# A change to a kernel

A Trainium2 kernel in raw Bass. Each change is traced through the code before it is run; then its result is given, and at the end why.

## The inputs

From the reference program:

~~~python
D_MODEL = 1024
BATCH = 1
SEQ = 512
DEPTH = 1
N_HEADS = 8
HEAD_DIM = 64
V_DIM = 2 * HEAD_DIM
QK_WIDTH = N_HEADS * 2 * HEAD_DIM
ATTN_WIDTH = N_HEADS * V_DIM
Q_BLOCK = 128
SSM_WIDTH = D_MODEL // 2
SSM_GROUP = 16
SSM_GROUPS = SSM_WIDTH // SSM_GROUP
SSM_STATE = 64
DT_MIN = 1e-3
DT_MAX = 1e-1
D_FF = 4 * D_MODEL
N_BUCKETS = 32
MAX_DISTANCE = 128
EPS = 1e-6
IN_WIDTH = 2 * QK_WIDTH + ATTN_WIDTH + SSM_WIDTH + 2 * D_MODEL
SPLITS = [QK_WIDTH, 2 * QK_WIDTH, 2 * QK_WIDTH + ATTN_WIDTH,
          2 * QK_WIDTH + ATTN_WIDTH + SSM_WIDTH,
          2 * QK_WIDTH + ATTN_WIDTH + SSM_WIDTH + D_MODEL]
kernel_name = 'hybrid_diffattn_s5_gated_block'
~~~

The reference program's inputs, by name, type and shape:

~~~text
x: float32 [1, 512, 1024]
g_mix: float32 [1, 1024]
w_in: float32 [1, 1024, 5632]
lambda_q1: float32 [1, 64]
lambda_k1: float32 [1, 64]
lambda_q2: float32 [1, 64]
lambda_k2: float32 [1, 64]
subln_g: float32 [1, 128]
rel_bias: float32 [32, 8]
ssm_a_re: float32 [1, 32, 64]
ssm_a_im: float32 [1, 32, 64]
ssm_log_dt: float32 [1, 32]
ssm_b_re: float32 [1, 32, 64, 16]
ssm_b_im: float32 [1, 32, 64, 16]
ssm_c_re: float32 [1, 32, 16, 64]
ssm_c_im: float32 [1, 32, 16, 64]
ssm_d: float32 [1, 512]
w_glu: float32 [1, 512, 2048]
w_out: float32 [1, 1024, 1024]
g_mlp: float32 [1, 1024]
w1: float32 [1, 1024, 4096]
w2: float32 [1, 4096, 1024]
g_final: float32 [1024]
~~~

## The kernel

This version passes the check below. Parts that the changes do not touch are left out, as marked.

~~~python
import math
from contextlib import ExitStack
import numpy as np
import concourse.bass as bass
from concourse import mybir
from concourse.alu_op_type import AluOpType as ALU
ACT = mybir.ActivationFunctionType
F32 = mybir.dt.float32
F32R = mybir.dt.float32r
P = 128
SEQ, D_MODEL = 512, 1024
N_HEADS, HEAD_DIM, V_DIM = 8, 64, 128
# ... lines 13 to 49 left out
def build(nc, x, g_mix, w_in, lambda_q1, lambda_k1, lambda_q2, lambda_k2, subln_g, rel_bias,
# ... lines 51 to 77 left out
    S = sb("S", [P, 2, PAIRS, CHUNKS])
# ... lines 79 to 160 left out
    ps = ctx.enter_context(nc.psum_tensor("ps", [P, 8, 512], F32))
# ... lines 162 to 197 left out
    qk_copied = sem("qk_copied"); qk_lo_done = sem("qk_lo_done")
    score_ready = sem("score_ready"); first_map = sem("first_map"); score_read = sem("score_read"); nmax_ready = sem("nmax_ready")
    exp_done = sem("exp_done"); att_step = sem("att_step"); wT_ready = sem("wT_ready")
    wT_copied = sem("wT_copied"); pv_done = sem("pv_done"); o_squared = sem("o_squared")
    o_gated = sem("o_gated"); rsub_step = sem("rsub_step"); mixed_done = sem("mixed_done")
    f_relu = sem("f_relu"); f_hi_done = sem("f_hi_done")
    f_sq = sem("f_sq"); f_lo_done = sem("f_lo_done"); out_ready = sem("out_ready"); gained = sem("gained")
    row2_ready = sem("row2_ready"); out_ready_hi = sem("out_ready_hi"); row2_gained = sem("row2_gained")
    row3_middle = sem("row3_middle"); row3_sides = sem("row3_sides")
    block = ctx.enter_context(nc.Block())
    def col_unit(w, c0):
        return w[:, c0:c0 + P].rearrange("(k p) n -> p k n", p=P)
    def row_unit(w, r0, c0):
        return w[r0:r0 + 2 * P, c0:c0 + 512].rearrange("(k p) n -> p k n", p=P)
    def unit_source(u):
        if u < U_V:
            return row_unit(w_in, 256 * u, COL_U)
        if u < U_GA:
            return row_unit(w_in, 256 * ((u - U_V) % 4), COL_V + 512 * ((u - U_V) // 4))
        if u < U_QK:
            return row_unit(w_in, 256 * ((u - U_GA) % 4), COL_GA + 512 * ((u - U_GA) // 4))
        if u < U_GS:
            return col_unit(w_in, ((u - U_QK) % 2) * COL_K + P * ((u - U_QK) // 2))
        if u < U_GLU:
            return row_unit(w_in, 256 * ((u - U_GS) % 4), COL_GS + 512 * ((u - U_GS) // 4))
        if u < U_OUT:
            c = (u - U_GLU) // 2
            return row_unit(w_glu, 256 * ((u - U_GLU) % 2), (1 - c % 2) * D_MODEL + 512 * (c // 2))
        if u < U_MLP:
            return row_unit(w_out, 256 * ((u - U_OUT) % 4), 512 * ((u - U_OUT) // 4))
    NATS = 3 * 12
    def up_source(c, n):
        c0 = 1024 * c + P * n
        return w1[:, c0:c0 + P].rearrange("(k p) n -> p k n", p=P)
    def down_source(c, m):
        x, y = ((0, 0), (0, 1), (1, 1), (1, 0))[m // 2]
        r0 = 1024 * c + 512 * (m % 2)
        rows = w2[r0:r0 + 512, 512 * y:512 * y + 512].rearrange("(k x p) n -> x p k n", x=2, p=P)
        return rows[x]
    def raw_slot(m):
        return raw[:, m, :] if m < RING else raw2[:, m - RING, :]
    def raw_pair(m):
        return raw[:, 2 * m:2 * m + 2, :] if m < 2 else raw2[:, 2 * m - 4:2 * m - 2, :]
    B11, B12, B22, B21 = (raw_pair(m) for m in range(4))
    def raw_landed(eng, c, m, down):
        if m < RING:
            eng.wait_ge(raw_in[m], 16 * (U_MLP // RING + 2 * c + down + 1))
        else:
            eng.wait_ge(raw2_in[m - RING], 16 * (2 * c + down + 1))
    def up_unit(c, n):
        return U_MLP + STEPS * c + n
    def turn_of(c, j):
        return 7 - j if c == LAST_FF and j in (3, 4) else j
    def product_unit(c, j, i):
        return U_MLP + STEPS * c + UPS + 2 * turn_of(c, j) + i
    def product_raw(j, i):
        return (raw_slot(i), raw_slot(6 + i), raw_slot(i), T1_w[:, i, :], raw_slot(2 + i), raw_slot(4 + i),
                raw_slot(6 + i))[j]
    def up_bank(c, n):
        return (6, 7, 0, 1, 6, 7, 6, 7)[n] if c == 0 else 6 + n % 2
    def product_bank(c, j, t):
        if c == LAST_FF and j >= 5:
            return 2 * (j - 5) + t
        return (0, 6, 2, 6, 4, 6, 6)[j] + t
    def product_done(eng, c, j, t):
        if t == 0:
            eng.wait_ge(nat_ready, NATS + PRODUCTS * c + turn_of(c, j) + 1)
        else:
            eng.wait_ge(unit_used, product_unit(c, j, 1) + 1)
    def last_unit(c):
        if c < 2:
            return U_V + 4 * c + 3
        if c < 4:
            return U_GA + 4 * (c - 2) + 3
        if c < 6:
            return U_GS + 4 * (c - 4) + 3
        if c < 10:
            return U_GLU + 2 * (c - 6) + 1
        return U_OUT + 4 * (c - 10) + 3
    def qk_bank(v):
        if v == 1:
            return B_SCORE
# ... lines 280 to 288 stand in the diff
        return ps[:, bank, c0:c0 + P * (i + 1)]
    def paired(n):
        return n < TOK * (N_HEADS - 1)
    def turned_bank(n):
        return B_QK if paired(n) and n % TOK == TOK - 1 else B_WT
    def scores_needed(n):
        return TOK * (n // TOK) + (1, 4, 4, 4)[n % TOK]
    def gate_bank(c, t):
        return (B_QK, B_GATE)[t % 2] if c == 4 else t
    def ut_bank(n):
        return (6, 7, 4, 5)[n]
    def turn_y_bank(k):
        return (5, 6, 7, 4)[k]
    def turn_bank(g, k):
        if g == 2 and k >= 4:
            return k - 4
        return B_T + k % 4
    B_COLS, B_FREE = 7, 6
    def x_turned(p, k):
        return ps[:, k % 4, 256 * (k // 4):256 * (k // 4) + 256]
    def pair_cols(p):
        return slice(256 * p, 256 * p + 256)
    def h_count(g, k):
        return KT * (g + 1) + k + 1 if g else k + 1
    def wait_rows(eng, c, t):
        if t < TOK - 1:
            eng.wait_ge(nat_ready, (TOK - 1) * c + t + 1)
        else:
            eng.wait_ge(unit_used, last_unit(c) + 1)
    @block.sync
    def _(sp):
        def load_x(t):
            sp.dma_start(mixA[:, t, :], x[0, P * t:P * t + P, :]).then_inc(x_in[t], 16)
        def load_raw(u):
            if u >= RING:
                sp.wait_ge(w_lo_done, u - RING + 1)
            dst = raw[:, u % RING, :]
            src = unit_source(u)
            sp.dma_start(dst.rearrange("p (k n) -> p k n", k=src.shape[1]), src).then_inc(raw_in[u % RING], 16)
        def load_bias(h):
            if h >= 2:
                sp.wait_ge(score_read, 2 * TOK * (h - 1))
            else:
                sp.wait_ge(taps_mm, 1)
                sp.wait_ge(frow_done, 16)
            for p0 in range(0, P, SKEW):
                src = bass.AP(frow_dram.tensor, h * SKEW * BIAS_W + P - 1 - p0, [[BIAS_W - 1, SKEW], [1, SEQ]])
                sp.dma_start(bias[p0:p0 + SKEW, h % 2, :], src).then_inc(bias_in[h % 2], 16)
        for p in range(2):
            load_x(2 * p)
            load_x(2 * p + 1)
            load_raw(2 * p)
            load_raw(2 * p + 1)
        for src, dst in ((ssm_log_dt[0].rearrange("(i two) -> i two", two=2), dtt[:, 0, :]),
                         (ssm_a_re[0].rearrange("(i two) s -> i (two s)", two=2), prm[:, 0, :]),
                         (ssm_a_im[0].rearrange("(i two) s -> i (two s)", two=2), prm[:, 1, :])):
            sp.dma_start(dst, src).then_inc(prm_in, 16)
        for src, dst in ((bass.AP(subln_g.tensor, 0, [[0, P], [1, V_DIM]]), gsub[:, :]),
                         (bass.AP(lambda_q1.tensor, 0, [[0, P], [1, HEAD_DIM]]), lamv[:, 0, 0, :]),
                         (bass.AP(lambda_k1.tensor, 0, [[0, P], [1, HEAD_DIM]]), lamv[:, 0, 1, :]),
                         (bass.AP(lambda_q2.tensor, 0, [[0, P], [1, HEAD_DIM]]), lamv[:, 1, 0, :]),
                         (bass.AP(lambda_k2.tensor, 0, [[0, P], [1, HEAD_DIM]]), lamv[:, 1, 1, :]),
                         (rel_bias, rb[:, :]), (onehot, oneh[:, :]),
                         (ssm_b_re[0].rearrange("(i two) s h -> (two s) i h", two=2), b_nat[:, 0, :, :]),
                         (ssm_b_im[0].rearrange("(i two) s h -> (two s) i h", two=2), b_nat[:, 1, :, :]),
                         (ssm_c_re[0].rearrange("(t g) h s -> (g h) t s", g=8), c_nat[:, 0, :, 0, :]),
                         (ssm_c_re[0].rearrange("(t g) h s -> (g h) t s", g=8), c_nat[:, 0, :, 1, :]),
                         (ssm_c_im[0].rearrange("(t g) h s -> (g h) t s", g=8), c_nat[:, 1, :, 0, :]),
                         (ssm_c_im[0].rearrange("(t g) h s -> (g h) t s", g=8), c_nat[:, 1, :, 1, :])):
            sp.dma_start(dst, src).then_inc(consts_in, 16)
        def load_u():
            sp.wait_ge(u_stored, 16)
            for g2 in range(2):
                src = bass.AP(u_dram.tensor, 256 * g2, [[CHUNK * SSM_WIDTH, CHUNKS], [SSM_WIDTH, CHUNK], [1, 256]])
                dst = u_nat[64 * g2:64 * g2 + 64, :, :, :].rearrange("p t i h -> p t (i h)")
                sp.dma_start(dst, src).then_inc(u_loaded, 16)
        def store_taps():
            sp.wait_ge(taps_set, 2 * UT)
            sp.dma_start(taps_dram.rearrange("(b p) n -> p b n", p=P), taps[:, :, :]).then_inc(taps_stored, 16)
        def load_toep():
# ... lines 369 to 516 left out
    def _(act):
# ... lines 518 to 880 left out
        for c0, done in ((512, row3_middle), (768, row3_sides)):
            part = x2[:, TOK - 1, c0:c0 + 256]
            nc.scalar.activation(part, part, ACT.Identity, scale=rstd[:, 2, TOK - 1:TOK]).then_inc(done, 1)
    @block.vector
    def _(dve):
# ... lines 886 to 1491 left out
        for c0, done in ((256, row3_middle), (0, row3_sides)):
            part = x2[:, TOK - 1, c0:c0 + 256]
            STT(out=part, in0=part, scalar=rstd[:, 2, TOK - 1:TOK], in1=gfin[:, c0:c0 + 256],
                op0=ALU.mult, op1=ALU.mult).then_inc(done, 1)
    @block.tensor
    def _(pe):
# ... lines 1498 to 1667 left out
            pe.wait_ge(taps_set, 1)
            for ri in range(2):
                for i in range(PAIRS):
                    for g2 in range(2):
                        half = slice(64 * g2, 64 * g2 + 64)
                        mm = nc.tensor.matmul(ps[half, B_S + 2 * ri + i // 8, 64 * (i % 8):64 * (i % 8) + 64],
                                              BT[:, i, ri, half], UTc[:, i, half], start=True, stop=True,
                                              tile_position=(0, 64 * g2))
                mm.then_inc(drive_mm, 1)
        def readouts(b):
            if b == 0:
                pe.wait_ge(S_turned, 64)
                pe.wait_ge(CL_kept, 2)
                pe.wait_ge(CL_crossed, 32)
                pe.wait_ge(toep_in, 16 * CHUNK)
            pe.wait_ge(score_read, 2 * TOK * (b + 1))
            for i in range(4 * b, 4 * b + 4):
                for g2 in range(2):
                    half = slice(64 * g2, 64 * g2 + 64)
                    nc.tensor.matmul(ps[half, B_Y, P * (i % 4):P * (i % 4) + P], UTc[:, i, half],
                                     toep[:, 2 * i + g2, :], start=True, stop=False, tile_position=(0, 64 * g2))
                for g2 in range(2):
                    half = slice(64 * g2, 64 * g2 + 64)
                    mm = nc.tensor.matmul(ps[half, B_Y, P * (i % 4):P * (i % 4) + P], Sx[:, g2, i, :],
                                          CLx[:, g2, i, :], start=False, stop=True, tile_position=(0, 64 * g2))
            mm.then_inc(y_mm, 1)
        def turn_y():
            pe.wait_ge(y_ordered, TOK)
            pe.wait_ge(y_copied, UT)
            for k in range(UT):
                if turn_y_bank(k) in (B_QK, B_GATE):
                    pe.wait_ge(nat_copied, 5 * TOK)
                else:
                    pe.wait_ge(score_read, 2 * BLOCKS)
                for t in range(TOK):
                    rows = y_rows[:, t, 4 * k:4 * k + 4, :, :].rearrange("p i g h -> p (i g h)")
                    mm = nc.tensor.transpose(ps[:, turn_y_bank(k), P * t:P * t + P], rows, ident[:, :])
                mm.then_inc(y_turned, 1)
        for u in range(U_V, U_QK):
            row_unit_mm(u, (u - U_V) // 4, (u - U_V) % 4, 4, hT_hi, hT_lo, None, 0)
            if u == U_V:
                turn_prm()
                bias_row()
            if u == U_V + 1:
                turn_c()
            if u == U_V + 3:
                turn_u()
            if u == U_BT:
                turn_bl(0)
            if u == U_BT + 1:
                turn_bl(1)
            if u == U_TAPS:
                kernel_taps()
            if u == U_DRIVE:
                drive()
        def qk_part(v, ks):
            u = U_QK + v
            if ks[0] == 0:
                pe.wait_ge(w_lo_done, u + 1)
                if v == 1:
                    pe.wait_ge(nat_copied, 3 * TOK + 1)
                elif v % 2:
                    pe.wait_ge(qk_lo_done, v - 1)
                    pe.wait_ge(score_read, 2 * TOK * (v // 2 - 1) + 4)
                elif v:
                    pe.wait_ge(qk_lo_done, v - 1)
                    if v >= 4:
                        pe.wait_ge(wT_copied, TOK * (v // 2 - 1))
                else:
                    pe.wait_ge(drive_read, 4)
            mm = col_mm(u, qk_bank(v), ks)
            if ks[-1] == KT - 1:
                unit_done(mm)
        for v in range(2):
            qk_part(v, range(KT))
        def scores(h):
            if h == 0:
                pe.wait_ge(nat_copied, 4 * TOK)
                pe.wait_ge(qk_lo_done, 2)
            else:
                pe.wait_ge(qk_copied, 2 * h + 2)
                pe.wait_ge(score_read, 2 * TOK * h)
            for i, m, part in SCORE_ORDER:
                if (i, m, part) == (2, 0, LO_HI):
                    pe.wait_ge(qk_lo_done, 2 * h + 1)
                if (i, m, part) == (2, 0, HI_LO):
                    pe.wait_ge(qk_lo_done, 2 * h + 2)
                if (i, m, part) == (1, 1, HI_HI):
                    pe.wait_ge(first_map, h + 1)
                if (i, m, part) == (TOK - 1, 1, HI_HI) and 1 <= h <= UT:
                    pe.wait_ge(y_copied, h)
                rows = slice(HEAD_DIM * m, HEAD_DIM * m + HEAD_DIM)
                q = qk_lo(0, h) if part == LO_HI else q_hi[:, h % 2, :]
                k = qk_lo(1, h) if part == HI_LO else k_hi[:, h % 2, :]
                mm = nc.tensor.matmul(score_place(TOK * h + i, m), q[rows, P * i:P * i + P], k[rows, 0:P * (i + 1)],
                                      start=(part == HI_HI), stop=(part == HI_LO))
                if (i, m, part) == (1, 0, HI_LO):
                    mm.then_inc(first_map, 1)
                if (i, m, part) == (0, 0, HI_LO):
                    mm.then_inc(score_ready, 1)
            mm.then_inc(score_ready, 3)
        def turn_w(n):
            pe.wait_ge(att_step, 3 * n + 3)
            i = n % TOK
            if paired(n) and i == TOK - 1:
                pe.wait_ge(qk_lo_done, 2 * (n // TOK) + 3)
            elif n and not (paired(n) and i == 1):
                pe.wait_ge(wT_copied, n)
            c0 = P if paired(n) and i == 1 else 0
            for j in range(i + 1):
                mm = nc.tensor.transpose(ps[:, turned_bank(n), c0 + P * j:c0 + P * j + P], Pm[:, n % 2, 0, P * j:P * j + P],
                                         ident[:, :])
            mm.then_inc(wT_ready, 1)
        def pv(n):
            h, i = n // TOK, n % TOK
            pe.wait_ge(wT_copied, n + 1)
            if i == 0 and h:
                pe.wait_ge(o_gated, TOK * h)
            for j in range(i + 1):
                mm = nc.tensor.matmul(ps[:, B_O, P * i:P * i + P], wT[:, n % 2, P * j:P * j + P],
                                      V[:, j, V_DIM * h:V_DIM * h + V_DIM], start=(j == 0), stop=(j == i))
            mm.then_inc(pv_done, 1)
        def gate_tile(t):
            nat_free(4, t)
            for r in range(4):
                u = U_GS + r
                pe.wait_ge(w_lo_done, u + 1)
                for k2 in range(2):
                    k = 2 * r + k2
                    tc_, wc = slice(P * t, P * t + P), slice(512 * k2, 512 * k2 + 512)
                    mm = mm3(ps[:, gate_bank(4, t), :], hT_hi[:, k, tc_], hT_lo[:, k, tc_], w_hi[:, u % RING, wc],
                             w_lo[:, u % RING, wc], k == 0, k == KT - 1)
                if t == TOK - 1:
                    unit_done(mm)
            if t < TOK - 1:
                mm.then_inc(nat_ready, 1)
        for h in range(N_HEADS - 1):
            a = TOK * h
            if h == 0:
                qk_part(2, range(0, 3))
            scores(h)
            if h:
                pv(a - 2)
                pv(a - 1)
            qk_part(2 * h + 2, range(0 if h else 3, KT))
            turn_w(a)
            turn_w(a + 1)
            qk_part(2 * h + 3, range(KT))
            pv(a)
            pv(a + 1)
            turn_w(a + 2)
            turn_w(a + 3)
            if h < UT:
                readouts(h)
        for n in range(TOK * (N_HEADS - 1), BLOCKS):
            if n % TOK == 0:
                scores(N_HEADS - 1)
                pv(n - 2)
                pv(n - 1)
            gate_tile(n % TOK)
            if n % TOK:
                pv(n - 1)
            turn_w(n)
        row_unit_mm(U_GS + 4, 5, 0, 4, hT_hi, hT_lo, None, 0, range(0, 1))
        pv(BLOCKS - 1)
        row_unit_mm(U_GS + 4, 5, 0, 4, hT_hi, hT_lo, None, 0, range(1, 2))
        turn_y()
        for u in range(U_GS + 4, U_GLU):
            row_unit_mm(u, 5, u - U_GS - 4, 4, hT_hi, hT_lo, None, 0, range(2, TOK) if u == U_GS + 4 else range(TOK))
# ... lines 1837 to 1952 left out
~~~

## The check

Each version is built for the chip and then run in the instruction-level simulator with its race detector on. The run must end, and the outputs must be finite and agree with the reference within bounds. A version can fail by a data race, a semaphore race, a deadlock, NaN or inf, wrong values, a read of memory that it has not written, or a refusal by the build. The simulator fills memory that was never written with NaN and refuses most reads of bytes that still belong to an earlier tile.

## Change 1, to the kernel above

~~~diff
--- before.py
+++ after.py
@@ -280,9 +280,10 @@
         return (B_QK, B_GATE)[v % 2]
     HI_HI, LO_HI, HI_LO = range(3)
     SCORE_ORDER = ((2, 0, 0), (2, 1, 0), (2, 0, 1), (2, 1, 1), (2, 0, 2), (2, 1, 2),
-                   (1, 0, 0), (0, 1, 0), (0, 1, 1), (1, 0, 1), (0, 1, 2), (1, 0, 2),
-                   (3, 1, 0), (0, 0, 0), (0, 0, 1), (3, 1, 1), (0, 0, 2), (3, 0, 0), (3, 1, 2),
-                   (3, 0, 1), (1, 1, 0), (1, 1, 1), (3, 0, 2), (1, 1, 2))
+                   (1, 0, 0), (0, 1, 0), (1, 0, 1), (0, 1, 1), (1, 0, 2), (0, 1, 2),
+                   (3, 0, 0), (3, 1, 0),
+                   (1, 1, 0), (0, 0, 0), (1, 1, 1), (0, 0, 1), (1, 1, 2), (0, 0, 2),
+                   (3, 0, 1), (3, 1, 1), (3, 0, 2), (3, 1, 2))
     def score_place(n, m):
         i = n % TOK
         bank, c0 = ((B_SCORE + m, 0), (5, 256 * m), (B_SCORE + m, P), (6 + m, 0))[i]
~~~

### Trace

1. The diff has one hunk, in `SCORE_ORDER`. The i=2 triples stay. The (1,0) and (0,1) triples now alternate regularly. (3,0,0) moves ahead of (3,1,0). The (1,1) and (0,0) triples follow in alternation, and the remaining (3,0) and (3,1) parts come last. Banks touched are B_SCORE, B_SCORE+1, 5, 6 and 7. Semaphores whose position moves are `first_map`, `score_ready` and the `y_copied` wait.

2. Is every product still issued once, in a legal order? The lines hold 6+6+2+6+4 = 24 entries, which is 4 rows × 2 maps × 3 parts. Each (i, m) has part 0 before 1 before 2. So `start=(part == HI_HI)` opens each group and `stop=(part == HI_LO)` ends it. No term is lost or doubled.

3. Can one group's start clear another open group? By `score_place`, bank B_SCORE+m holds row 2 at columns 128..511 and row 0 at 0..127. (2,0,2) and (2,1,2) are entries 5 and 6. (0,1,0) is entry 8 and (0,0,0) is entry 16, so row 2 is complete before either start. Bank 5 holds row 1, map 0 at 0..255 and map 1 at 256..511. (1,0,2) is entry 11 and (1,1,0) is entry 15, so map 0 is complete. Bank 6 has only (3,0) and bank 7 only (3,1), so leaving both open over six other matmuls clears nothing. The Trainium skill's PSUM page says first_mm clears bits over a bank and keeps the data, so finished sums survive.

4. Do different row tiles meet in one bank? `rows = slice(HEAD_DIM * m, ...)` puts map 0 on SBUF partitions 0..63 and map 1 on 64..127, which are different row tiles. The PSUM page warns that such writes to one bank collide. Banks B_SCORE+m and 6+m each see one m. Bank 5 sees both: `(1, 0, HI_LO)` increments `first_map`, and `(1, 1, HI_HI)` waits for h+1. For h=0, entry 11 raises it to 1 and entry 15 waits for 1. For h=3 the value is 4, and for h=7 it is 8. The increment still precedes its wait in issue order, so the wait can neither hang nor pass early.

5. Crossing heads, (1,0,0) of head h follows (1,1,2) of head h-1 in bank 5. `score_read >= 2 * TOK * h` stands before the loop: 8 at h=1, 24 at h=3, 56 at h=7. Bank 5 as B_GATE, if it is that bank, is covered by `qk_copied >= 2 * h + 2`.

6. Does the early count cover what its reader needs? `scores_needed` gives 4h+1 for row 0 and 4h+4 for rows 1 to 3. The +1 rides on (0,0,2), entry 20. (0,1,2) is entry 12, and the TensorE page states that matmuls complete in program order, so both row 0 maps are in place. After entry 20 only (3,0,1), (3,1,1), (3,0,2) and (3,1,2) run, in banks 6 and 7. A reader of row 0 in the B_SCORE pair therefore meets no PE write. The old tail also wrote bank 5, so the new overlap is smaller.

7. The final `mm.then_inc(score_ready, 3)` now rides on (3,1,2). All 23 others were issued before it, so the total is 4 per head, as before.

8. The low-part waits are on (2,0,LO_HI) and (2,0,HI_LO), entries 3 and 5. Every later low use follows them, so `qk_lo` operands are ready.

9. What about `y_copied`? Its wait is attached to `(TOK - 1, 1, HI_HI)`. Formerly (3,1,0) was the first row-3 product, so the wait also held back (3,0,0). Now (3,0,0), writing all of bank 6, is issued before it. If B_Y were 6, then at h=1 the write could meet the reader of `readouts(0)`. If B_Y is 7, the wait still stands exactly before (3,1,0). `readouts` waits for `score_read` 8(b+1), meaning all rows, which fits a row-3 bank but does not choose between 6 and 7. B_Y's definition is left out. The wait names m=1, whose bank is 6+1 = 7, just as the first_map wait names the exact map that shares bank 5. The printed lines show no conflict, though they do not exclude one.

10. Could the wait hang? It still precedes (0,0,*) as before, and `readouts(h-1)` is issued before `scores(h)`. The newly earlier item is only the first_map wait, which PE itself satisfies. No cycle appears.

11. Weighing: counts, groups, row tiles and reader coverage all close. The riskiest access is (3,0,0) into bank 6 ahead of the `y_copied` wait. It is closed by that wait's condition on map 1 if the readouts use bank 7, as the condition suggests. A pass is forecast, with a data race on bank 6 as the alternative.

Verdict before the run: it passes the check (chance of passing: 77 in 100).

### Result

The version passed the check. It also gave the right result on a Trainium2 chip.

## Why change 1 passed

A near version failed with a data race:

~~~text
PsumBankConflict: PSUM bank conflict (core 0): PE WRITE(ps) and the earlier DVE READ(ps) both use PSUM bank 5, partitions 0-31, and nothing orders them: the earlier instruction is DVE instruction #275 and engine PE is only synchronized with DVE instructions through #274.
Prior Instruction I-2345 : DVE TensorTensor wait:S[qk_copied]>=4 out=[dt.float32r@k_lo_111_set+512:[[1024, 128], [1, 512]]] in=[dt.float32@ps_set+2560:[[4096, 128], [1, 512]], dt.float32@k_hi_64_set+512:[[1024, 128], [1, 512]]] op=AluOpType.subtract  update:S[qk_lo_done]++1
[cut]
~~~

From that version to this one:

~~~diff
--- before.py
+++ after.py
@@ -280,8 +280,9 @@
         return (B_QK, B_GATE)[v % 2]
     HI_HI, LO_HI, HI_LO = range(3)
-    SCORE_ORDER = ((1, 0, 0), (0, 1, 0), (1, 0, 1), (0, 1, 1), (1, 0, 2), (0, 1, 2),
-                   (2, 0, 0), (2, 1, 0), (2, 0, 1), (2, 1, 1), (2, 0, 2), (2, 1, 2),
+    SCORE_ORDER = ((2, 0, 0), (2, 1, 0), (2, 0, 1), (2, 1, 1), (2, 0, 2), (2, 1, 2),
+                   (1, 0, 0), (0, 1, 0), (1, 0, 1), (0, 1, 1), (1, 0, 2), (0, 1, 2),
+                   (3, 0, 0), (3, 1, 0),
                    (1, 1, 0), (0, 0, 0), (1, 1, 1), (0, 0, 1), (1, 1, 2), (0, 0, 2),
-                   (3, 0, 0), (3, 1, 0), (3, 0, 1), (3, 1, 1), (3, 0, 2), (3, 1, 2))
+                   (3, 0, 1), (3, 1, 1), (3, 0, 2), (3, 1, 2))
     def score_place(n, m):
         i = n % TOK
@@ -1749,7 +1750,7 @@
                 pe.wait_ge(score_read, 2 * TOK * h)
             for i, m, part in SCORE_ORDER:
-                if (i, m, part) == (1, 0, LO_HI):
+                if (i, m, part) == (2, 0, LO_HI):
                     pe.wait_ge(qk_lo_done, 2 * h + 1)
-                if (i, m, part) == (1, 0, HI_LO):
+                if (i, m, part) == (2, 0, HI_LO):
                     pe.wait_ge(qk_lo_done, 2 * h + 2)
                 if (i, m, part) == (1, 1, HI_HI):
~~~

The place that could most easily have broken is the first write to bank 5, `(1, 0, 0)`, now entry 7. K projections with odd v from 3 on also use bank 5. In the near version's message, a DVE subtract waits for `qk_copied>=4`, reads `ps_set+2560` (2560 / 512 = bank 5) into `k_lo`, and then increments `qk_lo_done`.

At head 1 the entry wait `pe.wait_ge(qk_copied, 2 * h + 2)` also asks for 4. It therefore proves the high copy but not this subtract. The near version opened with `(1, 0, 0)`, and its `qk_lo_done` waits stood at `(1, 0, LO_HI)` and `(1, 0, HI_LO)`, entries 3 and 5, after that write. The conflict follows, likely at head 1.

Here row 2 comes first, in the B_SCORE pair. Before `(2, 0, HI_LO)`, entry 5, stands `pe.wait_ge(qk_lo_done, 2 * h + 2)`, which is 4 at head 1. PE meets it two entries before touching bank 5. The rule is in the message and on the PSUM page: two engines on the same bank and quadrant must be ordered, whatever the address.

The trace in hindsight. The forecast was right, but the reason given for bank 5 was wrong. Step 5 says bank 5 "is covered by `qk_copied >= 2 * h + 2`". That wait leaves the `k_lo` subtract unordered. The cover is `qk_lo_done >= 2 * h + 2` at entry 5 (4 at head 1, 16 at head 7), before entry 7. Step 8 lists that wait but uses it for operands only.

Steps 2, 3, 4, 6 and 7 hold on recount: 24 entries, `first_map` raised at entry 11 and awaited at entry 15, `score_ready` at entries 20 and 24.

Step 9 rests on the unprinted B_Y and a guess from the wait's map. The pass settles for the simulator that the early `(3, 0, 0)` meets no unordered reader in bank 6. The correct chip result shows only that no harm appeared.

To carry over. When matmuls are reordered, take the first write to each shared PSUM bank and check that a wait before it covers the bank's last reader, here the low-part subtract and not just the high copy. Check a wait tied to one entry as protection for banks as well as for operands.
